# A change to a kernel

A Trainium2 kernel in Tile. Each change is traced through the code before it is run; then its result is given, and at the end why.

## The reference

~~~python
import jax, jax.numpy as jnp
from jax import lax
import numpy as np
D_MODEL = 1024
BATCH = 1
SEQ = 2048
DEPTH = 1
CHUNK = 64
Q_BLOCK = 128
N_HEADS = 8
D_LATENT = D_MODEL // 8
V_HEAD_DIM = 64
ATTN_WIDTH = N_HEADS * V_HEAD_DIM
IDX_HEADS = 8
IDX_DIM = 64
TOPK_MAX = 256
POOL_WINDOWS = (2, 4, 8, 16)
N_POOL_GROUPS = 4
POOL_WIDTH = D_MODEL // 2
POOL_GROUP = POOL_WIDTH // N_POOL_GROUPS
ROPE_THETA = 500000.0
ROPE_FRACTION = 4
D_FF = 11 * D_MODEL // 4
CONV_WIDTH = 3
LN_EPS = 1e-5
ALPHA = (2.0 * DEPTH) ** 0.25
BETA = (8.0 * DEPTH) ** -0.25
PROJ_SIZES = (N_HEADS * D_LATENT,
              D_LATENT,
              IDX_HEADS * IDX_DIM,
              IDX_HEADS,
              IDX_DIM,
              POOL_WIDTH,
              2 * D_MODEL)
PROJ_WIDTH = sum(PROJ_SIZES)
PROJ_SPLITS = tuple(int(v) for v in np.cumsum(PROJ_SIZES)[:-1])
kernel_name = "hybrid_sparse_pool_convffn_deepnorm"
def layer_norm(x, g, b):
    xf = x.astype(jnp.float32)
    mu = jnp.mean(xf, axis=-1, keepdims=True)
    var = jnp.mean(jnp.square(xf - mu), axis=-1, keepdims=True)
    return ((xf - mu) * lax.rsqrt(var + LN_EPS)).astype(x.dtype) * g + b
def rope_cos_sin(positions, dim):
    half = dim // ROPE_FRACTION // 2
    inv_freq = ROPE_THETA ** (-jnp.arange(half, dtype=jnp.float32) / half)
    ang = positions.astype(jnp.float32)[..., None] * inv_freq
    return jnp.cos(ang), jnp.sin(ang)
def apply_partial_rope(x, cos, sin):
    half = cos.shape[-1]
    r = 2 * half
    if x.ndim == 4:
        cos, sin = cos[:, :, None, :], sin[:, :, None, :]
    cos, sin = cos.astype(x.dtype), sin.astype(x.dtype)
    x1, x2 = x[..., :half], x[..., half:r]
    return jnp.concatenate([x1 * cos - x2 * sin, x2 * cos + x1 * sin, x[..., r:]], axis=-1)
def sparse_indexed_attention(q, k_lat, v_lat, q_idx, w_idx, k_idx):
    B, S, H, DL = q.shape
    topk = min(TOPK_MAX, S // 4)
    n_blocks = S // Q_BLOCK
    key_chunk = jnp.arange(S) // CHUNK
    attn_scale = DL ** -0.5
    idx_scale = IDX_DIM ** -0.5
    head_w_scale = IDX_HEADS ** -0.5
    gather = jax.vmap(lambda table, ids: table[ids])
    def one_block(blk):
        start = blk * Q_BLOCK
        qb = lax.dynamic_slice_in_dim(q, start, Q_BLOCK, axis=1)
        qib = lax.dynamic_slice_in_dim(q_idx, start, Q_BLOCK, axis=1)
        wib = lax.dynamic_slice_in_dim(w_idx, start, Q_BLOCK, axis=1)
        q_chunk = (start + jnp.arange(Q_BLOCK)) // CHUNK
        admissible = key_chunk[None, :] <= q_chunk[:, None]
        rel = jax.nn.relu(jnp.einsum('bqhd,bsd->bqhs', qib, k_idx).astype(jnp.float32) * idx_scale)
        idx_score = jnp.einsum('bqh,bqhs->bqs', wib.astype(jnp.float32) * head_w_scale, rel)
        idx_score = jnp.where(admissible[None], idx_score, -jnp.inf)
        _, sel = lax.top_k(idx_score, topk)
        valid = (sel // CHUNK) <= q_chunk[None, :, None]
        k_sel = gather(k_lat, sel)
        v_sel = gather(v_lat, sel)
        s = jnp.einsum('bqhd,bqkd->bqhk', qb, k_sel).astype(jnp.float32) * attn_scale
        s = jnp.where(valid[:, :, None, :], s, -jnp.inf)
        p = jax.nn.softmax(s, axis=-1).astype(v_sel.dtype)
        return jnp.einsum('bqhk,bqkd->bqhd', p, v_sel)
    out = lax.map(one_block, jnp.arange(n_blocks))
    return jnp.transpose(out, (1, 0, 2, 3, 4)).reshape(B, S, H, DL)
def multiscale_pool(u, w_pool, pool_scale):
    B, S, _ = u.shape
    cs = jnp.cumsum(u.astype(jnp.float32), axis=1)
    t = jnp.arange(S)
    means = []
    for g, w in enumerate(POOL_WINDOWS):
        csg = cs[..., g * POOL_GROUP:(g + 1) * POOL_GROUP]
        lagged = jnp.pad(csg, ((0, 0), (w, 0), (0, 0)))[:, :S]
        count = jnp.minimum(t + 1, w).astype(jnp.float32)[None, :, None]
        means.append((csg - lagged) / count)
    pooled = jnp.concatenate(means, axis=-1).astype(u.dtype) - u
    grouped = pooled.reshape(B, S, N_POOL_GROUPS, POOL_GROUP)
    mixed = jnp.einsum('bsgc,gcd->bsgd', grouped, w_pool).reshape(B, S, POOL_WIDTH)
    return mixed * pool_scale
def conv_ffn(x, conv_w, conv_b, w_up, w_down):
    h = x @ w_up
    h = lax.conv_general_dilated(h, conv_w[:, None, :], window_strides=(1,),
                                 padding=[(CONV_WIDTH - 1, 0)],
                                 dimension_numbers=('NWC', 'WIO', 'NWC'),
                                 feature_group_count=2 * D_FF) + conv_b
    gate, val = jnp.split(h, 2, axis=-1)
    return (jax.nn.silu(gate) * val) @ w_down
def setup_inputs(seed: int = 0) -> dict:
    key = jax.random.key(seed)
    ks = jax.random.split(key, 18)
    def nrm(k, shape, scale):
        return jax.random.normal(k, shape, jnp.float32) * scale
    x = nrm(ks[0], (BATCH, SEQ, D_MODEL), 1.0)
    offsets = jax.random.randint(ks[1], (BATCH, 1), 0, 4096, dtype=jnp.int32)
    positions = (offsets + jnp.arange(SEQ, dtype=jnp.int32)[None, :]).astype(jnp.int32)
    return {
        "x": x,
        "positions": positions,
        "w_in": nrm(ks[2], (DEPTH, D_MODEL, PROJ_WIDTH), D_MODEL ** -0.5),
        "w_uv": nrm(ks[3], (DEPTH, N_HEADS, D_LATENT, V_HEAD_DIM), D_LATENT ** -0.5),
        "w_attn_branch": nrm(ks[4], (DEPTH, ATTN_WIDTH, D_MODEL), ATTN_WIDTH ** -0.5),
        "w_pool": nrm(ks[5], (DEPTH, N_POOL_GROUPS, POOL_GROUP, POOL_GROUP), POOL_GROUP ** -0.5),
        "pool_scale": 1.0 + nrm(ks[6], (DEPTH, POOL_WIDTH), 0.1),
        "w_pool_branch": nrm(ks[7], (DEPTH, POOL_WIDTH, D_MODEL), POOL_WIDTH ** -0.5),
        "w_out": nrm(ks[8], (DEPTH, D_MODEL, D_MODEL), BETA * D_MODEL ** -0.5),
        "ln1_g": 1.0 + nrm(ks[9], (DEPTH, D_MODEL), 0.02),
        "ln1_b": nrm(ks[10], (DEPTH, D_MODEL), 0.02),
        "conv_w": nrm(ks[11], (DEPTH, CONV_WIDTH, 2 * D_FF), CONV_WIDTH ** -0.5),
        "conv_b": nrm(ks[12], (DEPTH, 2 * D_FF), 0.01),
        "w_ffn_up": nrm(ks[13], (DEPTH, D_MODEL, 2 * D_FF), D_MODEL ** -0.5),
        "w_ffn_down": nrm(ks[14], (DEPTH, D_FF, D_MODEL), BETA * D_FF ** -0.5),
        "ln2_g": 1.0 + nrm(ks[15], (DEPTH, D_MODEL), 0.02),
        "ln2_b": nrm(ks[16], (DEPTH, D_MODEL), 0.02),
    }
def reference(x, positions, w_in, w_uv, w_attn_branch, w_pool, pool_scale, w_pool_branch,
              w_out, ln1_g, ln1_b, conv_w, conv_b, w_ffn_up, w_ffn_down, ln2_g, ln2_b):
    B, S, _ = x.shape
    cos_q, sin_q = rope_cos_sin(positions, D_LATENT)
    cos_i, sin_i = rope_cos_sin(positions, IDX_DIM)
    for l in range(DEPTH):
        proj = x @ w_in[l]
        q, c_kv, q_idx, w_idx, k_idx, pool_in, gate_logits = jnp.split(proj, PROJ_SPLITS, axis=-1)
        q = apply_partial_rope(q.reshape(B, S, N_HEADS, D_LATENT), cos_q, sin_q)
        k_lat = apply_partial_rope(c_kv, cos_q, sin_q)
        q_idx = apply_partial_rope(q_idx.reshape(B, S, IDX_HEADS, IDX_DIM), cos_i, sin_i)
        k_idx = apply_partial_rope(k_idx, cos_i, sin_i)
        attn = sparse_indexed_attention(q, k_lat, c_kv, q_idx, w_idx, k_idx)
        attn = jnp.einsum('bshd,hde->bshe', attn, w_uv[l]).reshape(B, S, ATTN_WIDTH)
        branch_a = attn @ w_attn_branch[l]
        branch_b = multiscale_pool(pool_in, w_pool[l], pool_scale[l]) @ w_pool_branch[l]
        gate_a, gate_b = jnp.split(jax.nn.sigmoid(gate_logits), 2, axis=-1)
        mixed = (gate_a * branch_a + gate_b * branch_b) @ w_out[l]
        x = layer_norm(ALPHA * x + mixed, ln1_g[l], ln1_b[l])
        ffn = conv_ffn(x, conv_w[l], conv_b[l], w_ffn_up[l], w_ffn_down[l])
        x = layer_norm(ALPHA * x + ffn, ln2_g[l], ln2_b[l])
    return x
_drawn_inputs = setup_inputs
def setup_inputs(seed=0):
    import zlib
    import numpy as np
    out = dict(_drawn_inputs(seed))
    spreads = {}
    factors = {'ln1_g': 2.723, 'ln1_b': 2.801, 'conv_b': 8.0, 'ln2_g': 2.865, 'ln2_b': 2.858}
    for name, (base, spread) in spreads.items():
        noise = np.random.default_rng([zlib.crc32(name.encode()), seed]).standard_normal(out[name].shape)
        drawn = base * np.exp(spread * noise) if base else spread * noise
        out[name] = __import__('jax').numpy.asarray(drawn.astype(out[name].dtype))
    for name, factor in factors.items():
        out[name] = (out[name] * factor).astype(out[name].dtype)
    return out
~~~

## The kernel

This version passes the check below. Parts that the changes do not touch are left out, as marked.

~~~python
import heapq
import math
from contextlib import ExitStack
import concourse.bass as bass
import concourse.tile as tile
from concourse import mybir
from concourse.masks import make_identity
from concourse._compat import with_exitstack
F32 = mybir.dt.float32
F32R = mybir.dt.float32r
BF16 = mybir.dt.bfloat16
F16 = mybir.dt.float16
I32 = mybir.dt.int32
AF = mybir.ActivationFunctionType
OP = mybir.AluOpType
PSUM = bass.MemoryType.PSUM
S, D = 2048, 1024
P = 128
NB = S // P
G = 512
NG = S // G
RB = G // P
# ... lines 23 to 28 left out
HALO = 16
DFF = 2816
NF = DFF // P
EPS = 1e-5
ALPHA = 2.0 ** 0.25
C_Q, C_KV, C_IDX, C_POOL, C_GA, C_GB = 0, 1024, 1024, 1736, 2248, 3272
W_IDX = 712
ROT = 16
# ... lines 37 to 56 left out
P1AT = (2, 2)
P1N = 1
NFIRST = 1
# ... lines 60 to 66 stand in the diff
PIECE = 256
def drain(gen):
    for _ in gen:
# ... lines 70 to 117 left out
class Share:
    def __init__(self, gen, steps, of):
        self.gen, self.rate, self.credit, self.done = gen, steps / of, 0.0, False
    def tick(self):
        self.credit += self.rate
        while self.credit > 0 and not self.done:
            self.credit -= 1
            self.step()
# ... lines 126 to 133 left out
class Weights:
    def __init__(self, k, specs, pool=True, first=False, period=None):
        self.k, self.specs, self.pool, self.first, self.period = k, specs, pool, first, period
        self.raw, self.parts = {}, {}
# ... lines 138 to 153 left out
        for src in kept:
# ... lines 155 to 179 left out
    def get(self, i, ahead=3):
        self.split(i)
        for j in range(1, ahead + 1):
            self.load(i + j)
        self.split(i + 1)
        if self.period and i < self.period and self.period < len(self.specs):
            self.keep(i)
        return self.parts.pop(i)
class Kern:
    def __init__(self, ctx, tc, a, out):
# ... lines 190 to 199 left out
        self.first = self.front.enter_context(tc.tile_pool(name="early", bufs=1))
        self.rowpool = ExitStack()
        ctx.callback(self.rowpool.close)
        self.pre = self.rowpool.enter_context(tc.tile_pool(name="pre", bufs=8))
# ... lines 204 to 213 left out
    def T(self, shape, dt=F32):
        return self.big.tile(shape, dt, tag="s4", name=self._name("b"))
    def raw(self, shape):
        return self.T(shape)
    def M(self, shape, dt=F32):
        return self.mid.tile(shape, dt, tag="s2", name=self._name("m"))
    def C(self, shape, dt=F32, name="c"):
        n = self._name(name)
        return self.const.tile(shape, dt, tag=n, name=n)
    def sml(self, shape, dt=F32, tag="t", bufs=None):
        return self.sm.tile(shape, dt, tag=tag, name=self._name(tag), bufs=bufs)
    def PS1(self, shape=(P, 512), ahead=2):
        while len(self.open) > ahead:
            self.evict_step(self.open[0], True)
        return self.p1.tile(list(shape), F32, tag="p1", name=self._name("p1_"))
    def PS2(self, shape=(P, 1024)):
        return self.p2.tile(list(shape), F32, tag="p2", name=self._name("p2_"))
    def E(self, shape, dt=F32, name="e"):
        n = self._name(name)
        return self.first.tile(shape, dt, tag=n, name=n)
    def R(self, shape, dt=F32):
# ... lines 235 to 237 left out
        return self.rows8.tile(shape, dt, tag="rows", name=self._name("i"))
# ... lines 239 to 246 left out
    def L(self, shape, dt=F32):
        return self.more.tile(shape, dt, tag="more", name=self._name("l"))
# ... lines 249 to 251 left out
    def PS3(self, shape=(P, 2, 512)):
        return self.p3.tile(list(shape), F32, tag="p3", name=self._name("p3_"))
    def DT(self, shape, dt=F32, name="d"):
        n = self._name(name)
        return self.dram.tile(shape, dt, tag=n, name=n)
    def split(self, hi, lo, src, pool=False):
# ... lines 258 to 270 left out
    def split_new(self, src, pool=False):
        hi, lo = self.T(list(src.shape), F32R), self.T(list(src.shape), F32R)
        self.split(hi, lo, src, pool)
        return hi, lo
    def mm3(self, ps, ah, al, bh, bl, first, last, onto=False):
        mm = self.nc.tensor.matmul
        return [mm(ps, ah, bh, start=first, stop=False, skip_group_check=onto),
                mm(ps, ah, bl, start=False, stop=False, skip_group_check=onto),
                mm(ps, al, bh, start=False, stop=last, skip_group_check=onto)]
    def store(self, dst, src):
        self.stores.append((dst, src))
    def after(self, n, f):
        if n == 0:
            f()
        else:
            self.late.append([n, f])
# ... lines 287 to 289 left out
    def when(self, time, f):
# ... lines 291 to 355 left out
        for _ in range(2):
# ... lines 357 to 396 left out
    def setup(self):
# ... lines 398 to 410 left out
        self.d_cv = [self.DT([G, DL], name="cv") for _ in range(NG)]
        self.d_xT = [[self.DT([P, 2, 2, G], name="xT") for _ in range(DC // 2)] for _ in range(NG)]
        self.d_qi = [self.DT([P, IH * ID], name="qi") for _ in range(NB)]
        self.d_kT = [self.DT([P, G], name="kT") for _ in range(NG)]
        self.d_q = [self.DT([P, H, G], name="q") for _ in range(NG)]
        self.d_gm = [self.DT([P, DC, 2, G], name="gm") for _ in range(NG)]
        self.d_msk = [self.DT([P, P * (b + 1)], BF16, name="msk") for b in range(NB)]
        self.d_at = [self.DT([P, 4, G], name="at") for _ in range(NG)]
# ... lines 419 to 425 stand in the diff
            v = w[:, c0:c0 + n].rearrange("(k p) c -> p k c", p=P)
            return [v[:, 0:4], v[:, 4:8]]
        wpb = self.a["w_pool_branch"][0].rearrange("(k p) c -> p k c", p=P)
        specs = []
        self.wi = Weights(self, [cols(C_IDX, 256), cols(C_IDX + 256, 256), cols(C_IDX + 512, 200)], pool=False,
                          first=True)
        def block(c0):
            return [w[:, c0:c0 + P].rearrange("(k p) c -> p k c", p=P)]
        for g in range(NG):
# ... lines 435 to 439 left out
        self.nab = len(specs) // NG
        self.ab = Weights(self, specs, period=self.nab)
    def load_x(self, g, pairs=range(DC // 2)):
        for c in pairs:
            t = self.T([P, 2, G])
# ... lines 445 to 447 left out
        for _ in range(n):
# ... lines 449 to 467 left out
    def proj_t(self, ps, w, pairs=range(DC // 2)):
        (wh, wl), = w
# ... lines 470 to 475 left out
    def proj_r(self, ps, w, rb, n, pairs=range(DC // 2)):
        r = slice(rb * P, (rb + 1) * P)
        for dc in (2 * c + i for c in pairs for i in range(2)):
            xh, xl = self.xt[dc // 2]
            wh, wl = w[dc // 4]
# ... lines 481 to 503 left out
    def proj_index(self, g, done):
        nc = self.nc
        if g < 2:
            rows = [self.pre.tile([P, 704], F32, tag="pre", name=self._name("pre")) for _ in range(RB)]
        else:
            rows = [self.T([P, 704]) for _ in range(RB)]
        self.rows[g] = rows
# ... lines 511 to 554 left out
    def finish_index(self, g):
        nc = self.nc
        rows = self.rows.pop(g)
        krs, kds = self.M([P, RB, DL]), self.M([P, RB, 2, ID])
        for rb in range(RB):
# ... lines 560 to 580 left out
        for rb in range(RB):
# ... lines 582 to 594 left out
        base = g * self.nab + 4
# ... lines 596 to 617 left out
        g, c, rows = self.qpend.pop(0)
# ... lines 619 to 629 left out
        base = g * self.nab
# ... lines 631 to 654 left out
        st = {"cur": u, "s": 1}
# ... lines 656 to 658 left out
        def add():
            cur, s = st["cur"], st["s"]
            nxt = self.T([P, HALO + G])
            lo = HALO - (win - 2 * s)
            nc.gpsimd.tensor_tensor(nxt[:, lo:], cur[:, lo:], cur[:, lo - s:HALO + G - s], op=OP.add)
            st["cur"], st["s"] = nxt, 2 * s
# ... lines 665 to 692 left out
        ps = self.PS1()
# ... lines 694 to 702 left out
        base = g * self.nab + 8
# ... lines 704 to 778 left out
        ps = self.PS2([P, IH, P])
# ... lines 780 to 784 left out
        hi = self.T(list(ps.shape), F32R)
        nc.scalar.activation(hi, ps, AF.Copy)
        yield self.clocks.act
        lo = self.T(list(ps.shape), F32R)
        nc.vector.tensor_tensor(lo, ps, hi.bitcast(F32), op=OP.subtract)
# ... lines 790 to 809 left out
            def add(rl):
                if h == 0:
                    nc.vector.tensor_scalar(row[:, lo:hi], rl, wsc, None, op0=OP.mult)
                else:
                    nc.vector.scalar_tensor_tensor(row[:, lo:hi], rl, wsc, row[:, lo:hi], op0=OP.mult, op1=OP.add)
                left[0] -= 1
# ... lines 816 to 856 left out
        for half in sets:
# ... lines 858 to 917 left out
        last = self.sml([P, 4], I32, tag="F", bufs=10)
# ... lines 919 to 931 left out
        for k, half in enumerate((sets[0], [b for one in sets[1:] for b in one])):
# ... lines 933 to 1006 left out
        g, rb = divmod(b, RB)
# ... lines 1008 to 1021 left out
    def scores(self, b, hf):
# ... lines 1023 to 1035 left out
        st = self.unit[(b, hf)] = {"p": [], "sum": self.sml([P, 4, 2], tag="ssum", bufs=10), "np": npc}
# ... lines 1037 to 1070 left out
    def values(self, b, hf):
        nc = self.nc
        st = self.unit.pop((b, hf))
        acc = []
# ... lines 1075 to 1093 left out
        def tail(oh, ol, r):
# ... lines 1095 to 1105 left out
            at = self.M([P, 2, 2, P])
# ... lines 1107 to 1126 left out
    def attention_start(self):
# ... lines 1128 to 1130 left out
        for b, _ in units:
            self.ends.append(self.ends[-1] + b + 1)
        self.spos, self.sdone = 0.0, False
        def chain():
            for b, hf in units:
                for part in self.scores(b, hf):
                    yield part * (b + 1)
        self.schain = chain()
    def ahead(self, tpos):
        t = tpos + LEAD
# ... lines 1141 to 1145 left out
        else:
            part = (t - self.ends[u]) / (self.ends[u + 1] - self.ends[u])
            target = self.ends[u + 1] + part * (self.ends[u + 2] - self.ends[u + 1])
        self.scores_to(target)
    def scores_to(self, target):
        while not self.sdone and self.spos < target - 1e-6:
            step = next(self.schain, None)
            if step is None:
                self.sdone = True
            else:
# ... lines 1156 to 1161 stand in the diff
            if u + 1 == len(self.units):
                self.wab = [self.mix_load("w_attn_branch", k, True) for k in range(4)]
# ... lines 1164 to 1169 stand in the diff
    def load_norm(self, g, b):
        t = []
        for n in (g, b):
            v = self.T([P, D])
            self.nc.sync.dma_start(v, self.a[n].partition_broadcast(P).rearrange("p o d -> p (o d)"))
            t.append(v)
        return t
    def moments(self, y):
        nc = self.nc
        st = self.sml([P, 2, nc.vector.BN_STATS_DIM], tag="bn")
        for i in range(2):
            nc.vector.bn_stats(st[:, i], y[:, i * 512:(i + 1) * 512])
        mv = self.sml([P, nc.vector.BN_AGGR_DIM], tag="mv")
        nc.vector.bn_aggr(mv, st)
        return mv
    def layer_norm(self, y, gb):
# ... lines 1186 to 1190 left out
        nc.vector.scalar_tensor_tensor(y, y, mv[:, 0:1], gb[0], op0=OP.subtract, op1=OP.mult)
        nc.vector.scalar_tensor_tensor(y, y, r, gb[1], op0=OP.mult, op1=OP.add)
# ... lines 1193 to 1203 left out
    def mix_load_half(self, n, pool):
        c, kk = divmod(n, DC // 2)
        t = self.T([P, 2, 512])
        src = self.a["w_out"][0].rearrange("(k p) c -> p k c", p=P)
        self.nc.sync.dma_start(t, src[:, 2 * kk:2 * kk + 2, c * 512:(c + 1) * 512])
        hi, lo = ((self.T if c else self.L)([P, 2, 512], F32R) for _ in range(2))
        self.split(hi, lo, t, pool)
        return hi, lo
    def transpose_x1(self, b, y):
        ps = self.PS3([P, DC, P]) if self.p3 else self.PS2([P, DC, P])
        for dc in range(DC):
            self.nc.tensor.transpose(ps[:, dc], y[:, dc * P:(dc + 1) * P], self.ident)
        t = (self.T if b // RB + 1 == NG else self.L)([P, DC, P])
        self.nc.scalar.activation(t, ps, AF.Copy)
        rb = b % RB
        self.nc.scalar.dma_start(self.d_x1T[b // 8][:, b // RB % 2, :, rb * P:(rb + 1) * P], t)
        self.nc.scalar.dma_start(self.d_x1[b], y)
    def combine_x(self, hf):
        nc = self.nc
        for k in range(4):
            u, v = self.T([P, 2, G]), self.T([P, 2, G])
            nc.sync.dma_start(u, self.d_x1T[hf][:, :, k])
            nc.sync.dma_start(v, self.d_x1T[hf][:, :, k + 4])
            yield
            b11, b12, b21, b22 = u[:, 0], u[:, 1], v[:, 0], v[:, 1]
            nc.vector.tensor_tensor(b11, b12, b11, op=OP.subtract)
            nc.vector.tensor_tensor(b12, b22, b12, op=OP.subtract)
            nc.vector.tensor_tensor(b22, b22, b11, op=OP.subtract)
# ... lines 1232 to 1237 stand in the diff
        def load_at(g):
            t = [self.L([P, 2, G]) for _ in range(2)]
            for i in range(2):
# ... lines 1241 to 1243 left out
        def load_gm(n):
            if n < NG * DC:
                gm = [self.M([P, G]) for _ in range(2)]
                for i, t in enumerate(gm):
# ... lines 1248 to 1253 left out
        for g in range(NG):
            at = [self.split_new(t) for t in nxt]
            mixed = []
            for dc in range(DC):
                load_gm(g * DC + dc + 2)
                gm = gms.pop(0)
                ps = self.PS1()
                cs = slice(dc * P, (dc + 1) * P)
                for k in range(4):
                    wh, wl = self.wab[k]
# ... lines 1264 to 1268 left out
                mx = self.T([P, 2, G], F32R)
# ... lines 1270 to 1274 left out
            if g == 0:
                gb = self.load_norm("ln1_g", "ln1_b")
            ys = []
            for rb in range(RB):
                y = self.T([P, D])
                b = g * RB + rb
                nc.sync.dma_start(y, self.a["x"][0, b * P:(b + 1) * P, :])
                ys.append(y)
            beside = None
            if g + 1 < NG:
                nxt = load_at(g + 1)
                order = [(rb, c) for rb in range(RB) for c in range(2)]
                if g == 2:
                    beside = Share(self.combine_x(0), 8, 8)
# ... lines 1289 to 1295 stand in the diff
                ps = self.PS1()
                for dc in range(DC):
                    wh, wl = self.wo[c * 4 + dc // 2]
                    self.mm3(ps, mixed[dc][:, 0, r], mixed[dc][:, 1, r], wh[:, dc % 2], wl[:, dc % 2],
                             dc == 0, dc == DC - 1)
                nc.vector.scalar_tensor_tensor(ys[rb][:, cs], ys[rb][:, cs], ALPHA, ps, op0=OP.mult, op1=OP.add)
                if c:
                    b = g * RB + rb
                    self.layer_norm(ys[rb], gb)
                    self.after(5 if rb > 1 and g + 1 == NG else 3 if rb + 1 < RB else 4, lambda b=b, y=ys[rb]: self.transpose_x1(b, y))
                if beside:
                    beside.tick()
# ... lines 1308 to 1310 left out
    def up_load(self, q):
        if q >= 2 * NF or q in self.uraw:
            return
        j, part = divmod(q % NF, 2)
        c0 = part * DFF + 2 * j * P
        up = self.a["w_ffn_up"][0].rearrange("(k p) c -> p k c", p=P)
# ... lines 1317 to 1340 left out
    def x_load(self, hf, p):
        src = {0: self.d_x1T[hf][:, 0, :4], 4: self.d_x1T[hf][:, 0, 4:], 6: self.d_x1T[hf][:, 1, 4:],
# ... lines 1343 to 1348 left out
    def x_split(self, hf, p):
        nc = self.nc
        out = self.xs[hf, p] = []
        for lo in self.xraw1.pop((hf, p)):
            hi = self.T([P, 2, G], F32R)
# ... lines 1354 to 1356 left out
    def ffn_ahead(self):
        nc = self.nc
        rows = self.M([2 * NF, 4, P])
# ... lines 1360 to 1370 left out
    def at(self, time, f, *args):
        self.plan.append((time, len(self.plan), f, args))
    def emit(self, until):
        while self.plan and self.plan[0][0] < until:
            _, _, f, args = self.plan.pop(0)
            f(*args)
    def norm_stages(self, y, gb, act, dst):
        nc = self.nc
        mu, v, r, t = (self.sml([P, 1], tag=x, bufs=6) for x in ("nm", "nv", "nr", "nt"))
        if act:
            s, q = (self.sml([P, 1], tag=x) for x in ("ls", "lq"))
            junk = self.M([P, D], BF16)
            nc.scalar.activation(junk, y, AF.Copy, accum_out=s)
            nc.vector.tensor_scalar(mu, s, -1.0 / D, None, op0=OP.mult)
            yield
            junk = self.M([P, D], BF16)
            nc.scalar.activation(junk, y, AF.Square, bias=mu, accum_out=q)
            nc.vector.tensor_scalar(v, q, 1.0 / D, EPS, op0=OP.mult, op1=OP.add)
        else:
            mv = self.moments(y)
            nc.vector.tensor_scalar(v, mv[:, 1:2], EPS, None, op0=OP.add)
            nc.vector.tensor_scalar(mu, mv[:, 0:1], -1.0, None, op0=OP.mult)
        yield
        nc.gpsimd.tensor_tensor(r, v, self.mhalf, op=OP.pow)
        nc.vector.scalar_tensor_tensor(y, y, mu, gb[0], op0=OP.add, op1=OP.mult)
        nc.vector.scalar_tensor_tensor(t, r, v, r, op0=OP.mult, op1=OP.mult)
        nc.vector.tensor_scalar(t, t, -0.5, 1.5, op0=OP.mult, op1=OP.add)
        nc.vector.tensor_tensor(r, r, t, op=OP.mult)
# ... lines 1399 to 1418 stand in the diff
            for name in hi:
                at(t + hi[name], self.up_hi, q, name)
                at(t + lo[name], self.up_lo, q, name)
            for p in range(NSTEP):
                at(t + p * STEP, self.up_product, q, p)
            for p, when in ((0, 1.0), (1, 2.0), (2, 3.15), (3, 4.0), (5, 6.0), (6, 7.18)):
                at(t + when * STEP + 0.01, self.up_post, q, p)
            for i, when in ((1, 17.0), (0, 20.2)):
                at(t + when, self.conv_first, q, i)
            for i, when in ((1, 18.2), (0, 21.5)):
                at(t + when, self.conv_second, q, i)
            for i, when in ((1, 20.2), (0, 22.8)):
                at(t + when, self.conv_third, q, i)
            for i, when in ((1, 22.4), (0, 24.2)):
                at(t + when, self.silu, q, i)
# ... lines 1434 to 1460 stand in the diff
        w = self.uparts.pop((q, ("A11", "S2", "S3", "S1", "A12", "A22", "S4")[p]))
        made = self.made[q, p] = []
        for k in range(4):
            xh, xl = self.xs[hf, p][k // 2]
            made += self.mm3(dst, w[0][:, k], w[1][:, k], xh[:, k % 2], xl[:, k % 2], p < 4 and k == 0, k == 3, p > 3)
    def up_post(self, q, p):
        nc = self.nc
        f0, f1 = self.quads[q]
        if p == 0:
            u2 = self.u2[q] = self.M([P, 512])
            nc.scalar.activation(u2, f0[:, 0], AF.Copy)
            return
        u2 = self.u2[q]
        if p == 1:
            self.apart(nc.vector.tensor_tensor(u2, f1[:, 1], u2, op=OP.add), q, 2)
        elif p == 2:
            u3 = self.u3[q] = self.M([P, 512])
            nc.vector.tensor_tensor(u3, f1[:, 0], u2, op=OP.add)
        elif p == 3:
            self.apart(nc.vector.tensor_tensor(f1[:, 1], f0[:, 1], self.u3[q], op=OP.add), q, 4)
# ... lines 1481 to 1486 left out
    def conv_of(self, q, i):
        hf, r = divmod(q, NF)
        n = r % 2 * NF + r // 2 * 2 + i
        return hf, n, self.quads[q][i].rearrange("p q r -> p (q r)")
    def conv_first(self, q, i):
        nc, cw = self.nc, self.cw
        hf, n, v = self.conv_of(q, i)
# ... lines 1494 to 1500 left out
    def conv_second(self, q, i):
        hf, n, v = self.conv_of(q, i)
# ... lines 1503 to 1505 left out
    def conv_third(self, q, i):
        hf, n, v = self.conv_of(q, i)
# ... lines 1508 to 1511 left out
    def silu(self, q, i):
# ... lines 1513 to 1517 left out
        for c in range(2):
            nc.scalar.activation(g[:, c:c + 1], a[:, c:c + 1], AF.Copy, scale=g[:, c:c + 1])
    def gated(self, q, i):
        hf, n, v = self.conv_of(q, i)
# ... lines 1522 to 1528 stand in the diff
        nc.vector.tensor_tensor(he[:, :, 0], hl[:, :, 1], cw[:, 1], op=OP.mult)
# ... lines 1530 to 1643 stand in the diff
        nc.vector.tensor_scalar(v, mv[:, 1:2], EPS, None, op0=OP.add)
        nc.gpsimd.tensor_tensor(r, v, self.mhalf, op=OP.pow)
        for c in cs:
            nc.vector.scalar_tensor_tensor(y[:, c], y[:, c], mv[:, 0:1], gb[0][:, c], op0=OP.subtract, op1=OP.mult)
# ... lines 1648 to 1656 stand in the diff
                yield WAIT
            yield from self.index_scores(g)
        blocks = [b for g in groups for b in range(g * RB, (g + 1) * RB) if b >= 2]
        yield from self.select(blocks)
    def run(self):
        self.qpend, self.rows, self.wi_parts, self.keyed, self.selected = [], {}, [], -1, 1
        self.early, self.xr, self.xraw = {}, {}, {}
        self.qraw, self.qs, self.unit, self.avq, self.tails = {}, {}, {}, [], []
        self.pair, self.spill = {}, []
# ... lines 1666 to 1671 stand in the diff
        self.psc = self.M([4, P])
        self.nc.sync.dma_start(self.psc, self.a["pool_scale"].rearrange("o (g p) -> (o g) p", p=P))
        self.setup()
        self.wi.raw[0] = [self.wi.load_one(0, 0)]
        self.load_x(0, range(1, 2))
        self.wi.raw[0].append(self.wi.load_one(0, 1))
# ... lines 1678 to 1684 left out
        for g in range(NG):
            self.run_to_end(self.proj_index(g, done))
            while self.spill:
                self.store(*self.spill.pop(0))
            done = self.finish_index(g)
        self.load_parts(0, range(NFIRST, DC // 2))
        with self.tc.manual_schedule():
            for g in range(NG):
# ... lines 1693 to 1731 left out
~~~

## The check

Each version is built for the chip and then run in the instruction-level simulator with its race detector on. The run must end, and the outputs must be finite and agree with the reference within bounds. A version can fail by a data race, a semaphore race, a deadlock, NaN or inf, wrong values, a read of memory that it has not written, or a refusal by the build. The simulator fills memory that was never written with NaN and refuses most reads of bytes that still belong to an earlier tile. Tile gives a tile its slot at its first write; tiles of one tag take their slots in the order in which the code first writes them, while other ready work may be reordered; a deadlock over slots is found when the kernel is built.

## Change 1, to the kernel above

~~~diff
--- before.py
+++ after.py
@@ -60,7 +60,7 @@
 NSTEP = 7
 STEP = 2.72
 PERIOD = NSTEP * STEP
-LASTF = 6
+DSTEPS = 7 * (DFF // P // 2)
 FINE = "fine"
 WAIT = "wait"
 SCAN = 2.2
@@ -419,7 +419,9 @@
         self.d_x1 = [self.DT([P, D], name="x1") for _ in range(NB)]
         self.d_x1T = [self.DT([P, 2, DC, G], name="x1T") for _ in range(2)]
         self.d_c = [self.DT([P, 4, 4, G], name="xc") for _ in range(2)]
-        self.d_h = [[self.DT([P, 1024], name="h") for _ in range(NF)] for _ in range(2)]
+        self.d_h = [[self.DT([P, 2, 512], name="h") for _ in range(NF)] for _ in range(2)]
+        self.d_hs = [[self.DT([P, 3, 512], name="hs") for _ in range(NF // 2)] for _ in range(2)]
+        self.d_wt = [self.DT([P, 4, 512], name="wt") for _ in range(NF // 2)]
         self.I = {}
         w = self.a["w_in"][0]
         def cols(c0, n):
@@ -1156,6 +1158,7 @@
                 self.spos += step
     def attention(self):
         tpos = 0
+        sums = self.combine_w()
         for u, (b, hf) in enumerate(self.units):
             self.ahead(tpos)
             self.scores_to(self.ends[u + 1])
@@ -1164,6 +1167,8 @@
             for _ in self.values(b, hf):
                 tpos += 1
                 self.ahead(tpos)
+                if tpos > 24 and tpos % 4 == 0:
+                    next(sums, None)
                 yield
         while self.avq or self.tails:
             self.advance(0)
@@ -1232,6 +1237,25 @@
             nc.vector.tensor_tensor(b21, b21, b22, op=OP.subtract)
             self.store(self.d_c[hf][:, 0:2, k], u)
             self.store(self.d_c[hf][:, 2:4, k], v)
+            yield
+    def combine_w(self):
+        nc = self.nc
+        w = self.a["w_ffn_down"][0]
+        for j in range(NF // 2):
+            b11, b12, b21, b22 = t = [self.M([P, 512]) for _ in range(4)]
+            for i, o in enumerate(t):
+                r = (2 * j + i // 2) * P
+                nc.sync.dma_start(o, w[r:r + P, i % 2 * 512:(i % 2 + 1) * 512])
+            yield
+            yield
+            nc.gpsimd.tensor_tensor(b11, b12, b11, op=OP.subtract)
+            nc.gpsimd.tensor_tensor(b12, b22, b12, op=OP.subtract)
+            yield
+            nc.gpsimd.tensor_tensor(b22, b22, b11, op=OP.subtract)
+            nc.gpsimd.tensor_tensor(b21, b21, b22, op=OP.subtract)
+            yield
+            for i, o in enumerate(t):
+                self.store(self.d_wt[j][:, i], o)
             yield
     def mix_out(self):
         nc = self.nc
@@ -1289,7 +1313,7 @@
             else:
                 order = [(rb, c) for c in range(2) for rb in range(RB)]
                 beside = Share(self.ffn_ahead(), 8, 8)
-                self.plan_up()
+                self.plan_ffn()
             for rb, c in order:
                 r = slice(rb * P, (rb + 1) * P)
                 cs = slice(c * 512, (c + 1) * 512)
@@ -1399,20 +1423,33 @@
         nc.vector.scalar_tensor_tensor(y, y, r, gb[1], op0=OP.mult, op1=OP.add)
         self.store(dst, y)
     def ffn(self):
-        yield from self.up()
-        yield from self.down()
-    def plan_up(self):
-        at = self.at
+        with self.tc.manual_schedule():
+            for n in range(2 * (NF * NSTEP + DSTEPS) + 8):
+                self.emit((n + 1) * STEP - 0.001)
+                yield STEP
+            self.emit(1e9)
+        for _ in range(3):
+            yield 0
+        self.last_rows()
+    def plan_ffn(self):
         self.ab, self.quads, self.u2, self.u3 = {}, {}, {}, {}
         self.hl = self.C([P, 2 * NF, 2], name="hl")
         self.he = self.C([P, 2 * NF, 2], name="he")
+        half = NF * PERIOD + DSTEPS * STEP
+        for hf in range(2):
+            self.plan_up(hf, hf * half)
+            self.plan_down(hf, hf * half + NF * PERIOD)
+        self.plan.sort()
+    def plan_up(self, hf, base):
+        at = self.at
         lo = {"A11": -5.4, "S2": -2.8, "S3": -1.5, "S1": -0.2, "A12": 2.4, "A22": 3.7, "S4": 5.0}
         hi = {"A11": -7.5, "S2": -5.3, "S1": -4.6, "S3": -2.7, "A12": 0.1, "A22": 0.6, "S4": 3.4}
-        for q in range(2 * NF):
-            t = q * PERIOD
+        for r in range(NF):
+            q = hf * NF + r
+            t = base + r * PERIOD
             if q == 0:
                 at(-42, self.up_load, 0)
-            at(max(t - 27, -20), self.up_load, q)
+            at(max(t - 27, base - 20 if hf == 0 else t - 27), self.up_load, q)
             for when, *args in ((-8.0, "S1", "A21", "A22", OP.add), (-6.7, "S2", "S1", "A11", OP.subtract),
                                 (-4.1, "S3", "A11", "A21", OP.subtract), (1.1, "S4", "A12", "S2", OP.subtract)):
                 at(t + when, self.up_sum, q, *args)
@@ -1434,27 +1471,25 @@
             if q % 2:
                 for i, when in ((1, 25.2), (0, 26.4)):
                     at(t + when, self.gated, q, i)
-        for p, (a, b) in enumerate(((-38, -24), (-21, -14), (-18, -9), (-16, -4), (-0.6, 6.5), (-0.4, 9), (-0.2, 11.5))):
-            at(a, self.x_load, 0, p)
-            at(b, self.x_split, 0, p)
-        t = (NF - 1) * PERIOD
-        for p in range(NSTEP):
-            at(t + p * STEP - (3 if p == 0 else 0.1), self.x_load, 1, p)
-            at(t + (p + 1) * STEP + 7, self.x_split, 1, p)
-        at(NF * PERIOD + 11.7, self.halos)
-        self.combining = self.combine_x(1)
-        for n in range(8):
-            at((n // 2 + 4) * 2 * PERIOD + (12 if n % 2 else 0), next, self.combining)
-        t = 2 * NF * PERIOD
-        for n in range(3):
-            at(t - 16 + n, self.down_load, n)
-        for n in range(2):
-            at(t - 11 + 4 * n, self.down_split, n)
-        self.plan.sort()
+                for n, when in ((0, 27.8), (1, 31.2)):
+                    at(t + when, self.hidden_sums, q, n)
+                    at(t + when + 2.8, self.hidden_store, q, n)
+        if hf == 0:
+            rows = ((-38, -24), (-21, -14), (-18, -9), (-16, -4), (-0.6, 6.5), (-0.4, 9), (-0.2, 11.5))
+        else:
+            rows = ((-74, -62), (-62, -50), (-50, -38), (-38, -26), (-24, -12), (-2.6, 5.5), (-0.2, 9.5))
+        for p, (a, b) in enumerate(rows):
+            at(base + a, self.x_load, hf, p)
+            at(base + b, self.x_split, hf, p)
+        if hf == 0:
+            at(base + NF * PERIOD + 40, self.halos)
+            self.combining = self.combine_x(1)
+            for n in range(8):
+                at((n // 2 + 4) * 2 * PERIOD + (12 if n % 2 else 0), next, self.combining)
     def up_product(self, q, p):
         hf = q // NF
         if p == 0:
-            new = self.PS3 if q % 2 else self.PS2
+            new = self.PS3 if q % 2 != hf else self.PS2
             self.quads[q] = [new([P, 2, 512]) for _ in range(2)]
         f0, f1 = self.quads[q]
         dst = (f0[:, 0], f1[:, 1], f1[:, 0], f0[:, 1], f0[:, 0], f1[:, 0], f0[:, 1])[p]
@@ -1522,7 +1557,27 @@
         g = self.ab.pop((q - 1, i))
         del self.ab[q, i]
         self.nc.vector.tensor_tensor(g[:, 2:], v[:, :1022], g[:, 2:], op=OP.mult)
-        self.after(1, lambda: self.store(self.d_h[hf][q % NF // 2 * 2 + i], g))
+        self.hidden[i] = g
+    def hidden_sums(self, q, n):
+        nc = self.nc
+        (a11, a21), (a12, a22) = ((g[:, :512], g[:, 512:]) for g in self.hidden)
+        if n == 0:
+            s1, s2 = self.hsum = [self.M([P, 512]) for _ in range(2)]
+            nc.vector.tensor_tensor(s1, a21, a22, op=OP.add)
+            nc.vector.tensor_tensor(a21, a11, a21, op=OP.subtract)
+        else:
+            s1, s2 = self.hsum
+            s4 = self.M([P, 512])
+            self.hsum.append(s4)
+            nc.vector.tensor_tensor(s2, s1, a11, op=OP.subtract)
+            nc.vector.tensor_tensor(s4, a12, s2, op=OP.subtract)
+    def hidden_store(self, q, n):
+        hf, j = q // NF, q % NF // 2
+        store = self.nc.sync.dma_start
+        store(self.d_h[hf][2 * j + n].rearrange("p a r -> p (a r)"), self.hidden[n])
+        if n:
+            for i, t in enumerate(self.hsum):
+                store(self.d_hs[hf][j][:, i], t)
     def halos(self):
         nc, hl, he, cw = self.nc, self.hl, self.he, self.cw
         t = self.sml([P, 2 * NF], tag="he", bufs=1)
@@ -1530,114 +1585,136 @@
         nc.vector.tensor_tensor(t, hl[:, :, 0], cw[:, 0], op=OP.mult)
         nc.vector.tensor_tensor(he[:, :, 0], he[:, :, 0], t, op=OP.add)
         nc.vector.tensor_tensor(he[:, :, 1], hl[:, :, 1], cw[:, 0], op=OP.mult)
-    def up(self):
-        with self.tc.manual_schedule():
-            for n in range(2 * NF * NSTEP + 4):
-                self.emit((n + 1) * STEP - 0.001)
-                yield STEP
-            self.emit(1e9)
-            for _ in range(3):
-                yield 0
-    def down_load(self, i):
-        if i in self.draw or i >= NG * NF:
-            return
-        g, f = divmod(i, NF)
-        w, h = self.T([P, D]), self.T([P, 2, G], F32R)
-        self.nc.sync.dma_start(w, self.a["w_ffn_down"][0][f * P:(f + 1) * P, :])
-        self.nc.sync.dma_start(h[:, 1].bitcast(F32), self.d_h[g // 2][f][:, g % 2 * G:(g % 2 + 1) * G])
-        self.draw[i] = w, h
-    def down_split(self, i):
-        if i >= NG * NF:
-            return
-        nc = self.nc
-        w, h = self.draw[i]
-        self.dparts[i] = self.split_new_mixed(w), h
-        nc.scalar.activation(h[:, 0], h[:, 1].bitcast(F32), AF.Copy)
-        nc.vector.tensor_tensor(h[:, 1], h[:, 1].bitcast(F32), h[:, 0].bitcast(F32), op=OP.subtract)
-    def split_new_mixed(self, src):
-        hi, lo = self.T(list(src.shape), F32R), self.T(list(src.shape), F32R)
-        self.nc.scalar.activation(hi, src, AF.Copy)
-        self.nc.gpsimd.tensor_tensor(lo, src, hi.bitcast(F32), op=OP.subtract)
-        return hi, lo
-    def down(self):
-        nc = self.nc
-        gb = self.load_norm("ln2_g", "ln2_b")
-        norming = []
-        def tick():
-            for gen in list(norming):
-                if next(gen, "end") == "end":
-                    norming.remove(gen)
-        def out_rows(g, rb):
-            b = g * RB + rb
-            return self.out[0, b * P:(b + 1) * P, :]
-        def product(i, rb, c, first, last):
-            (wh, wl), h = self.dparts[i]
-            r, cs = slice(rb * P, (rb + 1) * P), slice(c * 512, (c + 1) * 512)
-            self.mm3(acc[rb][:, c], h[:, 0, r], h[:, 1, r], wh[:, cs], wl[:, cs], first, last)
-        def load_rows(g):
-            ys = []
-            for rb in range(RB):
-                y = self.T([P, D])
-                nc.sync.dma_start(y, self.d_x1[g * RB + rb])
-                ys.append(y)
-            return ys
-        def add(y, ps):
-            nc.vector.scalar_tensor_tensor(y, y, ALPHA, ps, op0=OP.mult, op1=OP.add)
-        def finish(g, rb, act):
-            y = ys[rb]
-            add(y, acc[rb].rearrange("p q r -> p (q r)"))
-            norming.append(self.norm_stages(y, gb, act, out_rows(g, rb)))
-        for g in range(NG):
-            acc = [self.PS2([P, 2, 512]) for _ in range(2)] + [self.PS3([P, 2, 512]) for _ in range(2)]
-            last = LASTF if g + 1 == NG else 0
-            head = 2 if g == 0 else 0
-            for f in range(NF - last):
-                i = g * NF + f
-                self.down_load(i + 3)
-                self.down_split(i + 2)
-                if f < head:
-                    if f == 0:
-                        yield 2.7
-                        continue
-                    for rbs in ((0, 1), (2, 3)):
-                        for n in range(head):
-                            for rb in rbs:
-                                for c in range(2):
-                                    product(g * NF + n, rb, c, n == 0, False)
-                else:
-                    for rb in range(RB):
-                        for c in range(2):
-                            product(i, rb, c, f == 0, f == NF - 1)
-                if f == NF - 3 - last:
-                    ys = load_rows(g)
-                if f:
-                    tick()
-                yield 5.4
-            if not last:
-                for rb in range(RB):
-                    finish(g, rb, True)
-        for f in range(NF - last, NF):
-            i = g * NF + f
-            self.down_load(i + 3)
-            self.down_split(i + 2)
-        yield 0
-        for rb in range(RB - 1):
-            for f in range(NF - last, NF):
-                for c in range(2):
-                    product(g * NF + f, rb, c, False, f == NF - 1)
-            finish(g, rb, False)
-            for _ in range(3):
-                tick()
-            yield 8.1
-        yield 0
-        y, ps = ys[RB - 1], acc[RB - 1]
+    def plan_down(self, hf, base):
+        at, J = self.at, NF // 2
+        D = J * STEP
+        for s in range(DSTEPS):
+            need = base + s * STEP
+            t = need - (24.0 * s / DSTEPS if hf else 0)
+            at(t - 13.6, self.down_load, hf, s)
+            at(t - 7.0, self.down_hi, hf, s, 1)
+            at(t - 6.3, self.down_hi, hf, s, 0)
+            at(t - 6.2, self.down_lo, hf, s, 1)
+            at(t - 5.5, self.down_lo, hf, s, 0)
+            if hf == 0 or s < 6 * J:
+                at(need, self.down_product, hf, s, range(4))
+        for rp in range(4):
+            at(base + D + 0.2 + rp * 1.2, self.down_post, hf, 1, rp)
+            for k in (2, 3, 4):
+                at(base + k * D + 0.2 + rp * 2.1, self.down_post, hf, k, rp)
+            for n, k in enumerate((5, 7, 8, 9)):
+                at(base + 5 * D + 0.2 + (2 * rp + n // 2) * 2.72 + n % 2 * 1.3, self.down_post, hf, k, rp)
+            t = base + 6 * D + 0.2 + rp * 4.0
+            at(t, self.down_post, hf, 6, rp)
+            self.plan_norm(t + 0.9, hf, 4 + rp, rp % 2 == 0)
+        at(base + 2 * D - 2, self.down_rows, hf, 0)
+        at(base + 4 * D - 2, self.down_rows, hf, 1)
+        at(base + 5 * D - 2, self.down_norm)
+        if hf == 0:
+            for rp in range(4):
+                t = base + 7 * D + 0.2 + rp * 3.0
+                at(t, self.down_post, hf, 10, rp)
+                self.plan_norm(t + 0.9, hf, rp, rp % 2 == 0)
+        else:
+            part = 3 * 0.2267
+            for n, rp in enumerate((0, 2, 1, 3)):
+                t = base + 6 * D + n * J * part
+                for j in range(J):
+                    if rp < 3:
+                        at(t + j * part, self.down_product, hf, 6 * J + j, (rp,))
+                if rp < 3:
+                    t += J * part + 0.7
+                    at(t, self.down_post, hf, 10, rp)
+                    self.plan_norm(t + 0.9, hf, rp, False)
+    def plan_norm(self, t, hf, rb, act):
+        def stage():
+            if (hf, rb) not in self.norming:
+                b = 8 * hf + rb
+                self.norming[hf, rb] = self.norm_stages(self.ys[rb], self.gb, act, self.out[0, b * P:(b + 1) * P, :])
+            next(self.norming[hf, rb], None)
+        for n in range(3 if act else 2):
+            self.at(t + n * 2.4, stage)
+    def down_load(self, hf, s):
+        k, j = divmod(s, NF // 2)
+        h0, h1, hs = self.d_h[hf][2 * j], self.d_h[hf][2 * j + 1], self.d_hs[hf][j]
+        a = (h0[:, 0], hs[:, 1], h1[:, 0], h0[:, 1], hs[:, 0], h1[:, 1], hs[:, 2])[k]
+        w0, w1 = (self.a["w_ffn_down"][0][(2 * j + i) * P:(2 * j + i + 1) * P] for i in range(2))
+        wt = self.d_wt[j]
+        b = (w0[:, :512], wt[:, 3], w1[:, :512], wt[:, 1], wt[:, 0], wt[:, 2], w1[:, 512:])[k]
+        h, w, raw = self.T([P, 2, 512], F32R), self.T([P, 2, 512], F32R), self.M([P, 512])
+        self.nc.sync.dma_start(raw, b)
+        self.nc.sync.dma_start(h[:, 1].bitcast(F32), a)
+        self.draw[hf, s] = raw
+        self.dparts[hf, s] = h, w
+    def down_hi(self, hf, s, of):
+        h, w = self.dparts[hf, s]
+        src = self.draw[hf, s] if of else h[:, 1].bitcast(F32)
+        self.nc.scalar.activation((h, w)[of][:, 0], src, AF.Copy)
+    def down_lo(self, hf, s, of):
+        h, w = self.dparts[hf, s]
+        if of:
+            self.nc.gpsimd.tensor_tensor(w[:, 1], self.draw.pop((hf, s)), w[:, 0].bitcast(F32), op=OP.subtract)
+        else:
+            self.nc.vector.tensor_tensor(h[:, 1], h[:, 1].bitcast(F32), h[:, 0].bitcast(F32), op=OP.subtract)
+    def down_product(self, hf, s, rps):
+        k, j = divmod(s, NF // 2)
+        if j == 0 and k not in (2, 6):
+            new = self.PS3 if (k in (0, 4)) == (hf == 1) else self.PS2
+            self.acc[k] = [new([P, 2, 512]) for _ in range(2)]
+        m = self.acc[{2: 0, 6: 4}.get(k, k)]
+        h, w = self.dparts[hf, s]
+        for rp in rps:
+            r = slice(rp * P, (rp + 1) * P)
+            self.mm3(m[rp // 2][:, rp % 2], h[:, 0, r], h[:, 1, r], w[:, 0], w[:, 1],
+                     j == 0 and k not in (2, 6), j == NF // 2 - 1, k in (2, 6))
+    def down_rows(self, hf, n):
+        for rb in range(4 * n, 4 * n + 4):
+            y = self.ys[rb] = self.L([P, D])
+            self.nc.sync.dma_start(y, self.d_x1[8 * hf + rb])
+    def down_norm(self):
+        self.gb = self.load_norm("ln2_g", "ln2_b")
+    def down_post(self, hf, k, rp):
+        nc = self.nc
+        m = {n: t[rp // 2][:, rp % 2] for n, t in self.acc.items()}
+        c1, c2 = slice(0, 512), slice(512, 1024)
+        def onto(y, x):
+            nc.vector.scalar_tensor_tensor(y, y, ALPHA, x, op0=OP.mult, op1=OP.add)
+        def add(out, a, b):
+            nc.vector.tensor_tensor(out, a, b, op=OP.add)
+        if k in (1, 4) and rp % 2 == 0:
+            self.du[k, rp // 2] = self.L([P, 2, 512])
+        u2 = self.du[1, rp // 2][:, rp % 2]
+        u3 = self.du[4, rp // 2][:, rp % 2] if k > 3 else None
+        if k == 1:
+            nc.scalar.activation(u2, m[0], AF.Copy)
+        elif k == 2:
+            add(u2, m[1], u2)
+        elif k == 3:
+            onto(self.ys[rp][:, c1], m[0])
+        elif k == 4:
+            add(u3, m[3], u2)
+        elif k == 5:
+            onto(self.ys[4 + rp][:, c2], m[4])
+        elif k == 6:
+            add(self.ys[4 + rp][:, c1], m[5], self.ys[4 + rp][:, c1])
+        elif k == 7:
+            add(self.ys[4 + rp][:, c2], self.ys[4 + rp][:, c2], u3)
+        elif k == 8:
+            onto(self.ys[rp][:, c2], u2)
+        elif k == 9:
+            onto(self.ys[4 + rp][:, c1], u3)
+        else:
+            add(self.ys[rp][:, c2], m[4], self.ys[rp][:, c2])
+    def last_rows(self):
+        nc, rb, gb = self.nc, 3, self.gb
+        y, ps = self.ys[rb], self.acc[4][1][:, 1]
         st = self.sml([P, 2, nc.vector.BN_STATS_DIM], tag="bn")
         cs = [slice(c * 512, (c + 1) * 512) for c in range(2)]
-        for c in range(2):
-            for f in range(NF - last, NF):
-                product(g * NF + f, RB - 1, c, False, f == NF - 1)
-            add(y[:, cs[c]], ps[:, c])
-            nc.vector.bn_stats(st[:, c], y[:, cs[c]])
+        nc.vector.bn_stats(st[:, 0], y[:, cs[0]])
+        for j in range(NF // 2):
+            self.down_product(1, 6 * (NF // 2) + j, (rb,))
+        nc.vector.tensor_tensor(y[:, cs[1]], ps, y[:, cs[1]], op=OP.add)
+        nc.vector.bn_stats(st[:, 1], y[:, cs[1]])
         mv = self.sml([P, nc.vector.BN_AGGR_DIM], tag="mv")
         nc.vector.bn_aggr(mv, st)
         v, r, t = (self.sml([P, 1], tag=x) for x in ("lv", "lr", "lt"))
@@ -1648,9 +1725,10 @@
         nc.vector.scalar_tensor_tensor(t, r, v, r, op0=OP.mult, op1=OP.mult)
         nc.vector.tensor_scalar(t, t, -0.5, 1.5, op0=OP.mult, op1=OP.add)
         nc.vector.tensor_tensor(r, r, t, op=OP.mult)
+        b = 8 + rb
         for c in cs:
             nc.vector.scalar_tensor_tensor(y[:, c], y[:, c], r, gb[1][:, c], op0=OP.mult, op1=OP.add)
-            nc.sync.dma_start(out_rows(g, RB - 1)[:, c], y[:, c])
+            nc.sync.dma_start(self.out[0, b * P:(b + 1) * P, c], y[:, c])
     def scores_and_selection(self, groups):
         for g in groups:
             while self.keyed < g:
@@ -1666,6 +1744,7 @@
         self.held, self.qparts, self.asked, self.pressing = [], {}, set(), False
         self.uraw, self.usum, self.uparts, self.xraw1, self.xs = {}, {}, {}, {}, {}
         self.draw, self.dparts, self.p3, self.plan, self.made = {}, {}, None, [], {}
+        self.hidden, self.acc, self.ys, self.du, self.norming = [None, None], {}, {}, {}, {}
         self.load_x(0, range(1))
         self.posi = self.M([NB, P], I32)
         self.nc.sync.dma_start(self.posi, self.a["positions"].rearrange("o (b p) -> (o b) p", p=P))
~~~

### Trace

1. Hunks in order.
 - Constants: `LASTF` goes, `DSTEPS = 7 * (DFF // P // 2)` comes.
 - Setup: `d_h` becomes `[P, 2, 512]`; new DRAM tiles `d_hs` and `d_wt`.
 - `attention`: advances `combine_w` every fourth `tpos` after 24.
 - `combine_w`: four M tiles per j, GpSimd subtractions, stores to `d_wt`.
 - `mix_out`: calls `plan_ffn`.
 - `ffn`, `plan_ffn`, `plan_up(hf, base)`: one timed plan for both halves, up then down in each.
 - `up_product`: PS2/PS3 choice now depends on `hf`.
 - `gated`, `hidden_sums`, `hidden_store`: hidden tiles kept in `self.hidden`, combined, then stored to `d_h` and `d_hs`.
 - `up`, `down` and their helpers are removed; `plan_down`, `plan_norm`, `down_*` and `last_rows` replace them.
 - `run`: new dictionaries.

2. Constants. DFF // P = 22, so NF // 2 = 11 and DSTEPS = 77. PERIOD = 7 * 2.72 = 19.04. NF * PERIOD = 418.88, and DSTEPS * STEP = 209.44, so `half` = 628.32. The removed `LASTF` was used in `down`, which is also removed.

3. Does `combine_w` give the right right-hand factors? It forms T1 = b12 - b11 in b11, T3 = b22 - b12 in b12, T2 = b22 - T1 in b22, and b21 - T2 = -T4 in b21. `d_wt` slots 0..3 hold T1, T3, -T4, T2. `down_load` takes wt3, wt1, wt0, wt2 for k = 1, 3, 4, 5, which is T2, T3, T1, -T4. These are SBUF operands on GpSimd, which is legal. Each j takes five resumptions to reach the yield after its stores, so 55 in all; the number of `tpos` ticks depends on left-out lines of `values`.

4. Are the left-hand factors right? With n = 0, `s1` = a21 + a22 and a21 becomes a11 - a21 = S3. With n = 1, `s2` = s1 - a11 and `s4` = a12 - s2. `d_h[2j]` holds A11 and S3, `d_h[2j+1]` holds A12 and A22, and `d_hs` holds S1, S2, S4. The `a` tuple for k = 0..6 gives A11, S2, A12, S3, S1, A22, S4. The products are P1, P6, P2, P7, P5, -P4, P3, the Winograd set, so this closes.

5. Are the outputs assembled correctly? k = 2 accumulates on acc[0], giving P1 + P2 for C11. u2 = P1 + P6, because post 1 copies m0 at D + 0.2 and later, before the k = 2 products from 2D. u3 = u2 + P7. Post 5 reads P5 and post 7 adds u3, giving C22. k = 6 accumulates P3 on acc[4] from 6D, after the last post 5 at 5D + 0.2 + 16.32 = 5D + 16.52, with D = 29.92. Post 6 adds -P4 to u3 for C21. Post 10 adds P5 + P3 to u2. ALPHA scales each half row once. This closes.

6. PSUM tags. In hf = 0 the last q = 21 has 21 % 2 = 1 != 0, so PS3; down k = 0 has True == False, so PS2. k = 1, 3, 5 take PS3 and k = 4 takes PS2, so k = 6 still finds P5 in PS2. In hf = 1, q = 22 takes PS3 (0 != 1), its predecessor there being k = 5. The last q = 43 takes PS2, and k = 0 takes PS3. The alternation holds. The Trainium skill's PSUM page says that a first matmul without its clearing flag accumulates where bits are set; k = 2 and 6 pass `first` False on purpose, onto banks that k = 0 and 4 opened over the same columns.

7. Who writes `d_h` before `down_load` reads it? The plan is sorted by time, and `emit` pops it from the front, so time order is code order. The writer is `at(t + when + 2.8, self.hidden_store, q, n)` for `((0, 27.8), (1, 31.2))`. With r = 21, t = base_up + 399.84. The n = 0 store is therefore at 399.84 + 30.6 = 430.44 and the n = 1 store at 433.84, both relative to the start of the half.

8. Reader in hf = 0. `need = base + s * STEP` with base = 418.88. First trip, s = 0: load at 405.28; the store of j = 0 is at 19.04 + 30.6 = 49.64. Trip s = 9: load at 429.76; the store of j = 9 (r = 19) is at 361.76 + 30.6 = 392.36. Trip s = 10: load at 418.88 + 27.2 - 13.6 = 432.48, against 430.44. It follows by 2.04. The k = 1 load with j = 10 (s = 21) is at 462.4, after 433.84. The first half closes.

9. Reader in hf = 1. `t = need - (24.0 * s / DSTEPS if hf else 0)` moves loads earlier. For s = 10 the shift is 240 / 77 = 3.117, so t = 446.08 - 3.117 = 442.963 and the load is at 442.963 - 13.6 = 429.363. `divmod(10, 11)` gives k = 0, j = 10, and `a` = `h0[:, 0]` = `d_h[1][20][:, 0]`. The only writer is `hidden_store(43, 0)`, with j = 43 % 22 // 2 = 10, writing `d_h[1][2 * 10]` at 430.44. The load stands 1.08 before the store in the sorted plan.

10. Could something close this? Both calls issue `nc.sync.dma_start` directly in their function, not through `self.store` or `after`, so neither is postponed. Each `d_h` tile has its own name and tag through `DT`, and no other call than `hidden_store(43, 0)` writes that tile. `emit` batches do not reorder. Both add the same `half`, so rounding cannot cover 1.08. Dependencies come from accesses already traced; when the load is traced, the tile has no write, so at best the later store is ordered after the read. The load takes bytes never written. Downstream, `down_hi` would copy them and the k = 0 product would carry them into C11 and u2 of all rows of the second half.

11. Other loads in hf = 1: s = 9 is far after its store. s = 21 loads at 418.88 + 57.12 - 6.545 - 13.6 = 455.85, after the 433.84 stores. Only s = 10 is early. `hidden` entries are overwritten 38.08 later, after their stores. The M and L slot totals depend on left-out pool lines, so no deadlock can be shown.

12. Weighing: the algebra, PSUM alternation and first half hold. The read of `d_h[1][20]` before its only write is fixed by the plan on every schedule. The forecast is a read of never-written memory, met at the load; NaN in the second half's rows would be its consequence.

Verdict before the run: it reads memory that it has not written, or goes out of bounds (chance of passing: 5 in 100).

### Result

The version produced NaN or inf.

~~~text
NonfiniteError: h141_246 has 65536 nan elements, 100%
~~~

## Trying a fix

Step 9 found this. `h141_246` fits an `h` tile of `d_h`, and 65536 = 128 * 512 fits the `h0[:, 0]` read, all of it NaN. A repair must put that load after 430.44; ramping from `s = J` spares the stores.

~~~diff
--- before.py
+++ after.py
@@ -1591,5 +1591,5 @@
         for s in range(DSTEPS):
             need = base + s * STEP
-            t = need - (24.0 * s / DSTEPS if hf else 0)
+            t = need - (24.0 * max(s - J, 0) / (DSTEPS - J) if hf else 0)
             at(t - 13.6, self.down_load, hf, s)
             at(t - 7.0, self.down_hi, hf, s, 1)
~~~

For s up to 11 the second half now loads when the first does, so s = 10 stands at 432.48, after the store at 430.44. Later shifts grow to 23.64 at s = 76, nearly the old 23.69, so splits still precede the last products. No shift exceeds its old value, so tiles are not held longer in the plan. Left-out slot totals, and a wrong value that the NaN hid, remain the risks. Chance of passing: 85 in 100.

The patched version passed the check.

The pass confirms that the early second-half load of step 9 was the fault and that no second one failed the check; the patched version was not run on a chip. The patch cures the order and gives up little: the second-half loads from s = 1 on have less lead in the plan, by at most 3.43, at s = 11.

"A repair must put that load after 430.44" is too strong: moving the n = 0 `hidden_store` more than 1.08 earlier, still after its `hidden_sums`, would also do.

## Why change 1 failed

For a read of a DRAM tile such as `d_h`, Tile draws a data dependency only to a write already traced, and `self.plan.sort()` with `emit` makes plan time the order of tracing. Before the change, `yield from self.up()` stood ahead of `yield from self.down()`, and the three `down_load` calls that `plan_up` placed early read, of `d_h`, only tiles of the first half.

A chip would be harmed too (not run): the program itself loads DRAM before its data is stored, so stale bytes would enter the k = 0 product of the second half.

The trace in hindsight. The cause was reached: step 9 decided it. The forecast called it a read of never-written memory; the run reported the same read by its content, NaN in an `h` tile; step 12 named NaN only as a consequence, in the second half's rows. The result settles step 10: nothing postponed the load past the store. Step 3's tick count and step 11's slot totals rested on left-out lines; the patched version shows that neither fails the check.

To carry over. When a change moves loads or stores in a plan sorted by time, recompute each load's time against its producer's store time, with the shift included. The tightest case here is the last index of the first pass, whose unshifted margin was only 2.04.
